# A change to a kernel

A Trainium2 kernel in Tile for eight cores. Each change is traced through the code before it is run; then its result is given, and at the end why.

## The inputs

From the reference program:

~~~python
D_MODEL = 1024
BATCH = 1
SEQ = 256
DEPTH = 2
GRID_W = 64
CTX_LEN = 256
M_HEADS = 4
M_HEAD_DIM = 128
M_WIDTH = M_HEADS * M_HEAD_DIM
M_CHUNK = 128
M_CONV = 5
MLA_HEADS = 8
MLA_Q_RANK = 256
MLA_KV_RANK = 128
MLA_NOPE = 64
MLA_ROPE = 32
MLA_V = 64
MLA_QK = MLA_NOPE + MLA_ROPE
G_HEADS = 8
G_KV_HEADS = 2
G_HEAD_DIM = 64
N_BRANCH = 3
BRANCH_W = 512
D_FF = 2816
Q_BLOCK = 128
ROPE_THETA = 10000.0
EPS = 1e-6
IN_SPLITS = (M_WIDTH, M_WIDTH, M_WIDTH, M_WIDTH, 4 * M_HEADS,
             MLA_Q_RANK, MLA_KV_RANK, MLA_ROPE,
             G_HEADS * G_HEAD_DIM, G_KV_HEADS * G_HEAD_DIM, G_KV_HEADS * G_HEAD_DIM,
             N_BRANCH * D_MODEL)
D_IN = sum(IN_SPLITS)
kernel_name = 'hybrid_mlstm_mla_gqa_prefix_block'
_drawn_inputs = setup_float32
def setup_float32(seed: int = 0) -> dict:
    key = jax.random.key(0)
    ks = jax.random.split(key, 24)
    f32 = jnp.float32
    D = D_MODEL
    def nrm(k, shape, scale):
        return jax.random.normal(k, shape, f32) * scale
    def gain(k, shape):
        return 1.0 + 0.02 * jax.random.normal(k, shape, f32)
    gk = jax.random.split(ks[8], 4)
    b_mgate = jnp.stack([
        nrm(gk[0], (DEPTH, M_HEADS), 0.1),
        jax.random.uniform(gk[1], (DEPTH, M_HEADS), f32, 3.0, 6.0),
        nrm(gk[2], (DEPTH, M_HEADS), 0.1),
        jax.random.uniform(gk[3], (DEPTH, M_HEADS), f32, 3.0, 6.0),
    ], axis=1)
    return {
        'x': nrm(ks[0], (BATCH, SEQ, D), 1.0),
        'c': nrm(ks[1], (BATCH, D), 1.0),
        'ctx': nrm(ks[2], (BATCH, CTX_LEN, D), 1.0),
        'c_ctx': nrm(ks[3], (D,), 1.0),
        'w_mod': nrm(ks[4], (DEPTH, D, 9 * D), 0.5 * D ** -0.5),
        'b_mod': nrm(ks[5], (DEPTH, 9 * D), 0.01),
        'g_norm': gain(ks[6], (DEPTH, 3, D)),
        'w_ffn_in': nrm(ks[7], (DEPTH, 2, D, 2 * D_FF), D ** -0.5),
        'w_ffn_out': nrm(ks[9], (DEPTH, 2, D_FF, D), D_FF ** -0.5),
        'w_in': nrm(ks[10], (DEPTH, D, D_IN), D ** -0.5),
        'b_mgate': b_mgate,
        'w_conv': nrm(ks[11], (DEPTH, M_CONV, 1, 2 * M_WIDTH), M_CONV ** -0.5),
        'g_mhead': gain(ks[12], (DEPTH, M_WIDTH)),
        'g_cq': gain(ks[13], (DEPTH, MLA_Q_RANK)),
        'g_ckv': gain(ks[14], (DEPTH, MLA_KV_RANK)),
        'w_uq': nrm(ks[15], (DEPTH, MLA_Q_RANK, MLA_HEADS * MLA_QK), MLA_Q_RANK ** -0.5),
        'w_ukv': nrm(ks[16], (DEPTH, MLA_KV_RANK, MLA_HEADS * (MLA_NOPE + MLA_V)), MLA_KV_RANK ** -0.5),
        'g_q_mla': gain(ks[17], (DEPTH, MLA_QK)),
        'g_k_mla': gain(ks[18], (DEPTH, MLA_QK)),
        'g_q_gqa': gain(ks[19], (DEPTH, G_HEAD_DIM)),
        'g_k_gqa': gain(ks[20], (DEPTH, G_HEAD_DIM)),
        'w_branch': nrm(ks[21], (DEPTH, N_BRANCH, BRANCH_W, D), BRANCH_W ** -0.5),
        'w_out': nrm(ks[22], (DEPTH, D, D), D ** -0.5),
    }
def setup_float32(seed=0):
    import zlib
    import numpy as np
    out = dict(_drawn_inputs(seed))
    spreads = {}
    factors = {'b_mod': 5.123,
     'g_norm': 8.0,
     'g_mhead': 44.571,
     'g_cq': 8.0,
     'g_ckv': 8.0,
     'g_q_mla': 8.0,
     'g_k_mla': 8.0,
     'g_q_gqa': 8.0,
     'g_k_gqa': 8.0}
    for name, (base, spread) in spreads.items():
        noise = np.random.default_rng([zlib.crc32(name.encode()), seed]).standard_normal(out[name].shape)
        drawn = base * np.exp(spread * noise) if base else spread * noise
        out[name] = __import__('jax').numpy.asarray(drawn.astype(out[name].dtype))
    for name, factor in factors.items():
        out[name] = (out[name] * factor).astype(out[name].dtype)
    return out
def setup_inputs():
    return {k: jnp.asarray(v).astype(jnp.bfloat16) for k, v in setup_float32(0).items()}
~~~

## The kernel

This version passes the check below. Parts that the changes do not touch are left out, as marked.

~~~python
import numpy as np
import concourse.bass as bass
from concourse import mybir
AF = mybir.ActivationFunctionType
ALU = mybir.AluOpType
AX = mybir.AxisListType
BF = mybir.dt.bfloat16
H = mybir.dt.float16
F32 = mybir.dt.float32
I32 = mybir.dt.int32
GRP = [list(range(8))]
EPS = 1e-6
ALL = ("core_a", "core_b", "hbm")
def input_shard_spec():
    return {
        "x": (None, ALL, None),
        "ctx": (None, ALL, None),
        "w_ffn_out": (None, None, ALL, None),
        "w_uq": (None, None, ALL),
        "w_ukv": (None, None, ALL),
        "w_branch": (None, None, None, ALL),
        "w_out": (None, ALL, None),
    }
def _tables():
# ... lines 25 to 29 left out
    def cs(inv):
        ang = np.concatenate([rows * inv, cols * inv], axis=-1)
        c, s = np.cos(ang), np.sin(ang)
        C = np.concatenate([c, c], -1)
        S = np.concatenate([-s, s], -1)
        return [a.reshape(2, 128, -1).transpose(1, 0, 2).reshape(128, -1) for a in (C, S)]
    i = np.arange(128)
    ident = np.eye(128)
    up = (i[:, None] <= i[None, :]).astype(np.float32)
    lo = (i[:, None] >= i[None, :]).astype(np.float32)
    gC, gS = cs(inv_g)
    mC, mS = cs(inv_m)
    const = np.concatenate([ident, up, lo, gC, gS, mC, mS], axis=1).astype(np.float32)
    mask = np.zeros((2, 128, 2, 2, 128), np.float32)
    for p in range(2):
        for j in range(2):
            s = 128 * j + i[:, None]
            q = 128 * p + i[None, :]
            mask[p, :, 0, j, :] = s <= q
            mask[p, :, 1, j, :] = s >= q
    return const, mask.reshape(2, 128, 512)
def kernel(tc, ins, outs):
    nc = tc.nc
    PE, SP = nc.tensor, nc.sync
    clk = dict(PE=25.8, V=25.8, A=25.8, G=25.8, t=25.8, last="PE", start=25.8, table="e")
    SWITCH = {AF.Ln: "l", AF.Exp: "e", AF.Tanh: "e"}
    def spend(e, cost):
        if e == "PE":
            s = max(clk["PE"], clk["start"])
        else:
            s = max(clk[e], clk["t"] + (0.2 if clk["last"] != e else 0.08))
        clk[e] = s + cost
        if e == "G" and 0.7 < cost < 0.75:
            return
        clk["t"] = max(clk["t"], clk[e]) if e == "PE" else clk[e]
        clk["last"] = e
    def size(ap):
        return int(np.prod(ap.shape[1:]))
    def half(*aps):
        return all(mybir.dt.size(x.dtype) == 2 and "PSUM" not in str(type(x.tensor)) for x in aps if hasattr(x, "dtype"))
    class Engine:
        def __init__(self, eng, name):
            self.eng, self.name = eng, name
        def __getattr__(self, op):
# ... lines 74 to 76 left out
            def call(*a, **k):
# ... lines 78 to 86 left out
                elif self.name == "A":
                    c = 0.05 + n * 0.00083
                    if op == "activation":
                        want = SWITCH.get(a[2])
                        if want and want != clk["table"]:
                            clk["table"] = want
                            c += 1.28
                else:
                    c = 0.05 + n * (0.0053 if op == "tensor_scalar" else 0.0021)
                    if len(a) > 3 and a[3] == ALU.pow:
                        c = 0.33 + 0.164 * n
                spend(self.name, c)
                return r
            return call
    V, A, G = Engine(nc.vector, "V"), Engine(nc.scalar, "A"), Engine(nc.gpsimd, "G")
    from contextlib import ExitStack
    es = ExitStack()
    with es:
        cst = es.enter_context(tc.sbuf_pool(name="cst", bufs=1))
        wm = es.enter_context(tc.sbuf_pool(name="wm", bufs=1))
        wf = es.enter_context(tc.sbuf_pool(name="wf", bufs=2))
        wi = es.enter_context(tc.sbuf_pool(name="wi", bufs=1))
        act = es.enter_context(tc.sbuf_pool(name="act", bufs=2))
        act1 = es.enter_context(tc.sbuf_pool(name="act1", bufs=1))
        att = es.enter_context(tc.sbuf_pool(name="att", bufs=4))
        xch = es.enter_context(tc.sbuf_pool(name="xch", bufs=1))
        pools = [
            (96, es.enter_context(tc.sbuf_pool(name="t0", bufs=2)), None),
            (512, es.enter_context(tc.sbuf_pool(name="t512", bufs=8)), "t512"),
            (1024, es.enter_context(tc.sbuf_pool(name="t1k", bufs=6)), "t1k"),
            (2048, es.enter_context(tc.sbuf_pool(name="t2k", bufs=5)), "t2k"),
        ]
        class tmp:
            @staticmethod
            def tile(shape, dt, name):
                n = int(np.prod(shape[1:])) * mybir.dt.size(dt)
                for lim, pool, tag in pools:
                    if n <= lim:
                        return pool.tile(shape, dt, name=name, tag=tag or name)
                raise ValueError(name)
        psA = es.enter_context(tc.psum_pool(name="psA", bufs=6))
        psS = es.enter_context(tc.psum_pool(name="psS", bufs=2))
        def PA(shape, dt=F32):
            return psA.tile(shape, dt, name="pa", tag="pa")
        def PB(shape, dt=F32):
            return psA.tile(shape, dt, name="pa", tag="pa")
        def PS(shape, dt=F32):
            return psS.tile(shape, dt, name="pss", tag="pss")
        last = {}
        def TT(out, a, b, op):
            last["V"] = V.tensor_tensor(out, a, b, op)
        def STT(out, a, s, b, op0, op1):
            last["V"] = V.scalar_tensor_tensor(out, a, s, b, op0, op1)
        def TS(out, a, s1, s2, op0, op1=None):
            if op1 is None:
                V.tensor_scalar(out, a, s1, None, op0)
            else:
                V.tensor_scalar(out, a, s1, s2, op0, op1)
        ev = {}
        def mm(out, l, r, start, stop):
            n = size(r) * 0.00051 * (4 if r.dtype == F32 else 1)
            spend("PE", max(0.027, n))
            PE.matmul(out, l, r, start=start, stop=stop)
        def S(lat=0.0, needs=(), hold=0, want=1, **sets):
            return lat, needs, sets, hold, want
        def tr(out, i, ident_):
            spend("PE", 0.107)
            PE.transpose(out, i, ident_)
        def bcast(dst, src, stream, **kw):
            with tc.collective(replica_groups=GRP, shared_outs=[dst], sems=1, stream=stream) as cc:
                (s,) = cc.sems
                inc = cc.remote_dma_broadcast_einops(dst, src, remote_sem=s, **kw)
                cc.wait_inc(s, inc, acquire=[dst])
        def allgather(dst, src, stream):
            bcast(dst, src, stream, repeat="R p f -> S p R f")
        def gather_tok(dst, src, stream):
            bcast(dst[:].rearrange("p k (r t) -> p k r t", r=8), src[:], stream, repeat="R p k t -> S p k R t")
        def alltoall(dst, src, stream):
            bcast(dst, src, stream, rearrange="R p S f -> S p R f")
        def rsqrt(v, shape, nm):
            y = tmp.tile(shape, F32, name="rq_y" + nm)
            G.tensor_tensor(y[:], v, nhalf[0 : shape[0], 0 : shape[1]], ALU.pow)
            return y[:]
        DC, DR = mybir.DependencyClass, mybir.DependencyReason
        bulk = []
        pace = [900 << 10]
        def load(out, in_, depth=None):
            i = SP.dma_start(out=out, in_=in_)
            n = int(np.prod(out.shape)) * mybir.dt.size(out.dtype)
            depth = pace[0] if depth is None else depth
            if depth:
                fly = 0
                for e, m in reversed(bulk):
                    fly += m
                    if fly > depth:
                        tc.add_manual_dep(i.ins, e, mybir.DependencyInfo(DC.Sync, DR.DATA), reason="paced load")
                        break
            bulk.append((i.ins.name, n))
# ... lines 185 to 193 left out
        NT = tab_np.shape[1]
        pg = G.partition_id()
        p_g = pg % 2
        p_p = PE.partition_id() % 2
        xt = [tmp.tile([32, 1024], BF, name="xt%d" % s) for s in range(2)]
        cv = cst.tile([128, 2, 8], BF, name="cv")
        SP.dma_start(out=cv[:, 0, :], in_=ins["c_ctx"][:].rearrange("(p k) -> p k", k=8))
        A.dma_start(out=cv[:, 1, :], in_=ins["c"][0, :].rearrange("(p k) -> p k", k=8))
        wm01 = wm.tile([128, 8, 256], BF, name="wm01")
# ... lines 203 to 207 left out
        tab = cst.tile([128, NT], F32, name="tab")
# ... lines 209 to 211 left out
        prow = cst.tile([48, 128], BF, name="prow")
        SP.dma_start(out=prow[:], in_=ins["g_norm"][:].rearrange("l n (t c) -> (l n t) c", c=128))
        brow = cst.tile([72, 2, 128], BF, name="brow")
        SP.dma_start(out=brow[:], in_=ins["b_mod"][:].rearrange("l (t c) -> t l c", c=128))
        def load_ffn(l, f, depth=None):
            w1 = wf.tile([128, 8, 2, 352], BF, name="w1")
            w2 = wf.tile([128, 3, 1024], BF, name="w2")
# ... lines 219 to 237 left out
        idb = cst.tile([128, 128], BF, name="idb")
        V.tensor_copy(idb[:], ident)
        idh = cst.tile([128, 128], H, name="idh")
        V.tensor_copy(idh[:], ident)
        onesf = cst.tile([128, 128], F32, name="onesf")
        V.memset(onesf[:], 1.0)
        nhalf = cst.tile([128, 4], F32, name="nhalf")
        V.memset(nhalf[:], -0.5)
        def bconst(val, nm):
            t = cst.tile([128, 128], BF, name=nm)
            V.memset(t[:], val)
            return t
# ... lines 250 to 252 left out
        wm28 = wm.tile([128, 8, 1152], BF, name="wmb", tag="wmb")
# ... lines 254 to 258 left out
        sv = cst.tile([128, 8, 2], H, name="sv")
        thc = cst.tile([128, 2, 8], F32, name="thc")
# ... lines 261 to 263 left out
        for s in range(2):
            ps = PS([128, 8, 32], BF)
            for k in range(8):
                PE.transpose(ps[:, k, :], xt[s][:, 128 * k : 128 * k + 128], idb[0:32, 0:32])
            xs = cst.tile([128, 8, 32], F32, name="x%d" % s)
            V.tensor_copy(xs[:], ps[:])
            x.append(xs)
        def mod_mm(wt, n, nm):
            ps = PS([128, n, 2])
            for i in range(n):
                for k in range(8):
                    mm(ps[:, i, :], wt(k, i), sv[:, k, :], k == 0, k == 7)
            o = cst.tile([128, n * 2], F32, name="mo" + nm)
            TS(o[:], ps[:].rearrange("p i s -> p (i s)"), 0.5, None, ALU.mult)
            d = cst.tile([128, 8, n * 2], F32, name="md" + nm)
            allgather(d[:], o[:], "m")
            return d
        mods = {}
        pt = PS([128, 48], BF)
        PE.transpose(pt[:], prow[:], idb[0:48, 0:48])
        par = cst.tile([128, 48], F32, name="par")
        V.tensor_copy(par[:], pt[:])
        ptb = PS([128, 2, 72], BF)
        for l in range(2):
            PE.transpose(ptb[:, l, :], brow[:, l, :], idb[0:72, 0:72])
        bT = cst.tile([128, 2, 72], F32, name="bT")
        V.tensor_copy(bT[:], ptb[:])
        def finish_mods(l, j0, j1, view):
            n = j1 - j0
            full = cst.tile([128, n, 8, 2], F32, name="mf%d_%d" % (l, j0))
# ... lines 294 to 299 left out
            for j in range(j0, j1):
                v = full[:, j - j0]
                if j % 3 == 1:
                    o = cst.tile([128, 8, 2], F32, name="mA%d_%d" % (l, j))
# ... lines 304 to 306 left out
                elif j % 3 == 2:
                    o = cst.tile([128, 8, 2], F32, name="mG%d_%d" % (l, j))
# ... lines 309 to 314 left out
        def small_params():
            load(tab[:, 128:NT], tab_d[:, 128:NT])
            prow2 = cst.tile([26, 128], BF, name="prow2")
# ... lines 318 to 324 left out
            gm_q = cst.tile([128, 2, 2, 96], BF, name="gmq")
            gg_q = cst.tile([128, 2, 2, 64], BF, name="ggq")
# ... lines 327 to 329 left out
            gmh = cst.tile([128, 2, 128], BF, name="gmh")
            load(gmh[:], ins["g_mhead"][:, bass.ds(h_sp * 128, 128)].unsqueeze(0).to_broadcast([128, 2, 128]))
            bgr = cst.tile([128, 2, 4, 4], BF, name="bgr")
            load(bgr[:], ins["b_mgate"][:].unsqueeze(0).to_broadcast([128, 2, 4, 4]))
            maskf = tmp.tile([128, 512], F32, name="maskf")
            load(maskf[:], mask_d[bass.ds(pid % 2, 1), :, :].rearrange("o p f -> p (o f)"))
            return prow2, gm_q, gg_q, gmh, bgr, maskf
        def small_compute(prow2, bgr, maskf):
            bg = cst.tile([128, 2, 4], F32, name="bg")
            V.tensor_copy(bg[:].rearrange("p l (g o) -> p (l g) o", o=1), bgr[:].rearrange("p l g h -> p (l g) h")[:, :, bass.ds(h_v, 1)])
            maskb = cst.tile([128, 2, 2, 128], H, name="maskb")
            V.tensor_copy(maskb[:].rearrange("p a b c -> p (a b c)"), maskf[:])
            pt2 = PS([128, 26], BF)
            PE.transpose(pt2[:], prow2[:], idb[0:26, 0:26])
            par2 = cst.tile([128, 26], F32, name="par2")
            V.tensor_copy(par2[:], pt2[:])
            return bg, maskb, par2
        def load_mixer(l):
            W = {}
            wqk = wi.tile([128, 8, 2, 128], BF, name="wqk")
            wt = wi.tile([128, 8, 324], BF, name="wt")
            wg16 = wi.tile([128, 8, 16], BF, name="wg16")
            wo = wi.tile([128, 8, 128], BF, name="wo")
            wgt = wi.tile([128, 8, 3, 128], BF, name="wgt")
            wl = wi.tile([128, 8, 416], BF, name="wl")
            wbm = wi.tile([128, 4, 128], BF, name="wbm")
            wbag = wi.tile([128, 8, 128], BF, name="wbag")
            wout = wi.tile([128, 1024], BF, name="wout")
            wuq = wi.tile([128, 2, 96], BF, name="wuq")
            wukv = wi.tile([128, 128], BF, name="wukv")
            def col(out, off, n):
                load(out, ins["w_in"][l, :, bass.ds(off, n)].rearrange("(k p) c -> p k c", p=128))
# ... lines 362 to 379 left out
            dg = wi.tile([128, 2, 5, 128], BF, name="dg")
            W.update(wqk=wqk, wt=wt, wo=wo, wgt=wgt, wl=wl, wbm=wbm, wbag=wbag, wout=wout, wuq=wuq, wukv=wukv, dg=dg, wg16=wg16)
            return W
        def prep_mixer(l, W):
            V.tensor_copy(
                W["wt"][:, :, 192:196].unsqueeze(3),
                W["wg16"][:].rearrange("p k (g h) -> p k g h", g=4)[:, :, :, bass.ds(h_v, 1)],
            )
            for qk in range(2):
                for j in range(5):
                    c = 6 + 10 * qk + 5 * l + j
                    TS(W["dg"][:, qk, j, :], idb[:], SC[2][:, c : c + 1], None, ALU.mult)
        SN = ("c", "l")
        SC = []
        def tok_rsqrt(ps, n, nm):
            v = tmp.tile([32, n], F32, name="nv" + nm)
            TS(v[:], ps, EPS, None, ALU.add)
            r = rsqrt(v[:], [32, n], nm)
            return r
        def tok_bcast(r, n):
            pb = PS([128, n, 32])
            for i in range(n):
                mm(pb[:, i, :], r[:, i : i + 1].to_broadcast([32, 128]), ident[0:32, 0:32], True, True)
            return pb
        def norm_gen(s, Aj, Bj, out, key):
            xs = x[s]
            sq = tmp.tile([128, 8, 32], BF, name="sq")
            A.activation(sq[:], xs[:], AF.Square, scale=1.0 / 32)
            xa = tmp.tile([128, 8, 32], F32, name="xa")
# ... lines 409 to 416 left out
            t = tmp.tile([128, 8, 32], F32, name="nt")
            TT(t[:], xa[:], pb[:].to_broadcast([128, 8, 32]), ALU.mult)
            h = act.tile([128, 8, 32], H, name="h" + SN[s])
            TT(h[:], t[:], Bj[:, :, s : s + 1].to_broadcast([128, 8, 32]), ALU.add)
            hall = xch.tile([128, 8, 256], H, name="hall" + SN[s])
# ... lines 422 to 424 left out
        def trans_gen(s, src, gate, nxt, out, key):
            dst = xch.tile([128, 8, 256], H, name="rs" + SN[s], tag="yag" + SN[s])
            alltoall(dst[:], src[s][:], SN[s])
            yield S(2.9, needs=["mods%d" % gate[0]] + (["mods%d" % nxt[0]] if nxt else []))
            ps = PS([128, 8, 32])
            for r in range(8):
                mm(ps[:].rearrange("p k t -> p (k t)"), idh[:], dst[:, r, :], r == 0, r == 7)
            t = tmp.tile([128, 8, 32], F32, name="ru")
            TT(t[:], ps[:], mods[gate][:, :, s : s + 1].to_broadcast([128, 8, 32]), ALU.mult)
            TT(x[s][:], x[s][:], t[:], ALU.add)
            if nxt:
                yield from norm_gen(s, mods[nxt[0], nxt[1] + 1], mods[nxt[0], nxt[1]], out, key)
        def out_proj(s, lhs, n_k, rhs, out, key, act_evac):
            src = act.tile([128, 8, 8, 32], H, name="osrc")
            for d2 in range(4):
                ps = PA([128, 2, 256])
                for e in range(2):
                    for k in range(n_k):
                        mm(ps[:, e, :], lhs(k, 2 * d2 + e), rhs(k), k == 0, k == n_k - 1)
                o = src[:, :, 2 * d2 : 2 * d2 + 2, :].rearrange("p r e t -> p e r t")
                i = ps[:].rearrange("p e (r t) -> p e r t", r=8)
                if d2 in act_evac:
                    A.copy(o, i)
                else:
                    V.tensor_copy(o, i)
                if d2 < 3:
                    yield S()
            out[s] = src[:].rearrange("p r k t -> p r (k t)")
            yield S(**{"src" + key: 0.0})
        def silu_gen(m, key):
            M, ps, u = UP[key, m]
            th = tmp.tile([128, 256], F32, name="fth")
            A.activation(th[0:M], ps[0:M, 0, :], AF.Tanh, scale=0.5)
            yield S(0.1, hold=1, want=0)
            t1 = tmp.tile([128, 256], F32, name="ft1")
            STT(t1[0:M], th[0:M], 1.0, ps[0:M, 0, :], ALU.add, ALU.mult)
            STT(u[0:M, m, :], t1[0:M], 1.0 / 32, ps[0:M, 1, :], ALU.mult, ALU.mult)
            yield S(**{"fu%s%d" % (key, m): 0.0})
        UP = {}
        def ffn_gen(s, h, w, out, key):
            hall = h[s][1]
            w1, w2 = w1w2[w]
            u = act.tile([128, 3, 256], H, name="u")
            for m in range(3):
                M = 128 if m < 2 else 96
                ps = PA([128, 2, 256])
                for ab in range(2):
# ... lines 472 to 479 left out
                    if ab == 0:
                        yield S(hold=1, want=0)
                UP[key, m] = (M, ps, u)
                yield S(needs=["fu%s%d" % (key, i) for i in range(3)] if m == 2 else [], **{"fb%s%d" % (key, m): 0.0})
            def lhs(k, d):
                M = 128 if k < 2 else 96
                return w2[0:M, k, 128 * d : 128 * d + 128]
            yield from out_proj(s, lhs, 3, lambda k: u[0 : (128 if k < 2 else 96), k, :], out, key, (0, 1, 3))
        def latents_gen(l, s, hs, W, lat):
            h = hs[s][0]
            ps = PS([128, 4, 32])
            for m in range(4):
                M = 128 if m < 3 else 32
                for k in range(8):
                    mm(ps[0:M, m, :], W["wl"][:, k, 128 * m : 128 * m + M], h[:, k, :], k == 0, k == 7)
            sq = tmp.tile([128, 3, 32], BF, name="lsq")
            A.activation(sq[:, 0:2], ps[:, 0:2, :], AF.Square, scale=1.0 / 16)
            A.activation(sq[:, 2], ps[:, 2, :], AF.Square, scale=128 ** -0.5)
            lr = tmp.tile([128, 3, 32], F32, name="lr")
            A.copy(lr[:], ps[:, 0:3, :])
            lt = act1.tile([128, 4, 32], H, name="lt" + SN[s])
# ... lines 501 to 503 left out
            p2 = PS([32, 2])
            mm(p2[:, 0:1], sq[:, 0, :], onb[:, 0:1], True, False)
            mm(p2[:, 0:1], sq[:, 1, :], onb[:, 0:1], False, True)
            mm(p2[:, 1:2], sq[:, 2, :], onb[:, 0:1], True, True)
            rt = tok_rsqrt(p2[:], 2, "l")
            yield S(0.1)
# ... lines 510 to 513 left out
            lall = xch.tile([128, 4, 256], H, name="lall" + SN[s])
            gather_tok(lall, lt, SN[s])
            lat[s] = lall
            yield S(**{"lall%d%d" % (l, s): 2.3})
        CQ = 0.25 * 128 ** -0.5
        def qk_gen(l, s, hs, W, queries, R):
            zp = act.tile([128, 2, 260], H, name="zp")
# ... lines 521 to 534 left out
            th = tmp.tile([128, 2, 256], F32, name="cth")
            A.activation(th[:, lo:2, :], pc[:, lo:2, :], AF.Tanh, scale=0.5)
            yield S(0.1, hold=1, want=0)
            kT = act1.tile([128, 256], H, name="kT" + SN[s])
            STT(kT[:], th[:, 1, :], 1.0, pc[:, 1, :], ALU.add, ALU.mult)
            R[s]["kT"] = kT
            if queries:
                qT = act1.tile([128, 128], H, name="qT" + SN[s])
# ... lines 543 to 545 left out
            yield S(**{"Q%d%d" % (l, s): 0.0})
        def tm_gen(l, s, hs, W, queries, R):
            v1 = act1.tile([128, 2, 129], H, name="v1" + SN[s])
            gv = act1.tile([128, 2, 64], H, name="gv" + SN[s])
            gt = act1.tile([128, 2, 4], F32, name="gt" + SN[s])
            V.memset(v1[:, :, 128:129], CQ)
            xn = act.tile([128, 2, 2, 64], F32, name="gxn")
            sq = tmp.tile([128, 2, 2, 64], F32, name="gsq")
            pts = []
            R[s].update(v1=v1, gv=gv, gt=gt)
            for t in range(2):
                pt_ = PA([128, 324])
                for k in range(8):
                    mm(pt_[:], hs[s][1][:, k, 128 * t : 128 * t + 128], W["wt"][:, k, :], k == 0, k == 7)
                A.activation(sq[:, t], pt_[:, 196:324].rearrange("p (a d) -> p a d", a=2), AF.Square, scale=0.125)
                TT(gt[:, t, :], pt_[:, 192:196], SC[0][:, l, :], ALU.add)
                A.activation(v1[:, t, 0:128], pt_[:, 0:128], AF.Copy, scale=CQ)
                V.tensor_copy(gv[:, t, :], pt_[:, 128:192])
                pts.append(pt_[:, 196:324])
                yield S(hold=1) if t == 0 else S(hold=2, want=0, **{"gt%d%d" % (l, s): 0.0})
            xb = yield from qk_norm(s, pts, sq, xn, gg_q[:, l], 64, 0, gC, gS, "g")
            yield S(0.1)
            R[s]["gq"], R[s]["gk"] = qk_T(s, xb, 64, "g", queries)
            yield S(**{"g%d%d" % (l, s): 0.0})
        def qk_norm(s, pts, sq, xn, gain, d, o, Ct, St, nm):
            vs = tmp.tile([128, 4], F32, name="gvs" + nm)
            V.tensor_reduce(vs[:], sq[:].rearrange("p t a d -> p (t a) d"), AX.X, ALU.add)
            v = tmp.tile([128, 4], F32, name="gvv" + nm)
            TS(v[:], vs[:], EPS, None, ALU.add)
            r = rsqrt(v[:], [128, 4], nm)
            yield S(0.1, hold=2, want=0)
            xb = act.tile([128, 2, 2, d], H, name=nm + "xb")
            dst = xb if s == 0 else xn
            for t in range(2):
                for a in range(2):
                    STT(dst[:, t, a, :], pts[t][:, d * a : d * a + d], r[:, 2 * t + a : 2 * t + a + 1], gain[:, a, :], ALU.mult, ALU.mult)
            n = d - o
            if s == 1:
                hf = n // 2
                t1 = tmp.tile([128, 2, 2, n], F32, name=nm + "r1")
                t2 = tmp.tile([128, 2, 2, n], F32, name=nm + "r2")
                for t in range(2):
                    Cb = Ct[:, t, :].unsqueeze(1).to_broadcast([128, 2, n])
                    TT(t1[:, t], xn[:, t, :, o:d], Cb, ALU.mult)
                    TT(t2[:, t, :, 0:hf], xn[:, t, :, o + hf : d], St[:, t, 0:hf].unsqueeze(1).to_broadcast([128, 2, hf]), ALU.mult)
                    TT(t2[:, t, :, hf:n], xn[:, t, :, o : o + hf], St[:, t, hf:n].unsqueeze(1).to_broadcast([128, 2, hf]), ALU.mult)
                TT(xb[:, :, :, o:d], t1[:], t2[:], ALU.add)
                if o:
                    A.copy(xb[:, :, :, 0:o], xn[:, :, :, 0:o])
            return xb
        def qk_T(s, xb, d, nm, queries):
            ps = PB([128, 2, 256], H)
            lo = 0 if queries else 1
            for a in range(lo, 2):
                for t in range(2):
                    tr(ps[0:d, a, 128 * t : 128 * t + 128], xb[:, t, a, :], idh[:])
            qkT = act1.tile([128, 2, 256], H, name=nm + "qkT" + SN[s])
            A.copy(qkT[0:d, lo:2], ps[0:d, lo:2])
            return qkT[0:d, 0, :], qkT[0:d, 1, :]
        def mla_gen(l, s, lat, W, queries, R):
            lall = lat[s]
            xn = act.tile([128, 2, 2, 96], F32, name="mxn")
            sq = tmp.tile([128, 2, 2, 96], F32, name="msq")
            mv = act1.tile([128, 2, 64], H, name="mv" + SN[s])
            pts = []
            for t in range(2):
                ps = PB([128, 256])
                def L(c, n=128):
                    return lall[0:n, c, 128 * t : 128 * t + 128]
                mm(ps[:, 0:96], L(0), W["wuq"][:, 0, :], True, False)
                mm(ps[:, 0:96], L(1), W["wuq"][:, 1, :], False, True)
                mm(ps[:, 96:160], L(2), W["wukv"][:, 0:64], True, True)
                mm(ps[:, 160:192], L(3, 32), idh[0:32, 0:32], True, True)
                mm(ps[:, 192:256], L(2), W["wukv"][:, 64:128], True, True)
                A.activation(sq[:, t], ps[:, 0:192].rearrange("p (a d) -> p a d", a=2), AF.Square, scale=96 ** -0.5)
                A.copy(mv[:, t, :], ps[:, 192:256])
# ... lines 622 to 627 left out
        def att_gen(l, s, hd, t, R, pTs):
# ... lines 629 to 634 left out
            for i, ks in enumerate(st):
                mm(ps[:, 256 * i : 256 * i + 256], q[:, 128 * t : 128 * t + 128], R[ks][hd + "k"], True, True)
            mx = tmp.tile([128, 1], F32, name="amx")
            V.reduce_max(mx[:], ps[:, 0:nk], AX.X)
            nm = tmp.tile([128, 1], F32, name="anm")
            TS(nm[:], mx[:], -scale, None, ALU.mult)
            pe = att.tile([128, 512], H, name="ape")
            sm = tmp.tile([128, 1], F32, name="asm")
            A.activation(pe[:, 0:nk], ps[:, 0:nk], AF.Exp, bias=nm[:], scale=scale, accum_out=sm[:])
            yield S(0.1, want=0)
            rc = tmp.tile([128, 1], F32, name="arc")
            V.reciprocal(rc[:], sm[:])
            di = att.tile([128, 128], H, name="adi")
# ... lines 648 to 650 left out
            for j in range(nj):
                mm(pp[:, j, :], pe[:, 128 * j : 128 * j + 128], di[:], True, True)
            if (l, s, hd) not in pTs:
                pTs[l, s, hd] = act.tile([128, 4, 256], H, name="pT")
            A.copy(pTs[l, s, hd][:, 0:nj, 128 * t : 128 * t + 128], pp[:, 0:nj, :])
            yield S(**{"a%s%d%d%d" % (hd, t, l, s): 0.0})
        def av_gen(l, s, hd, R, ys, pTs):
            st = [0] if s == 0 else [0, 1]
            nj = 2 * len(st)
            pT = pTs[l, s, hd]
            lo = 64 if hd == "g" else 0
            po = PS([128, 256])
            for j in range(nj):
                mm(po[lo : lo + 64, :], R[st[j // 2]][hd + "v"][:, j % 2, :], pT[:, j, :], j == 0, j == nj - 1)
            yo, yag = ys[s][0][lo : lo + 64, 128:384], ys[s][2][lo : lo + 64]
            A.copy(yo, po[lo : lo + 64, :])
            allgather(yag, yo, SN[s])
            yield S(**{"y%s%d%d" % (hd, l, s): 2.3, "d%s%d%d" % (hd, l, s): 0.0})
        def mg_gen(l, s, R, gs):
            gt = R[s]["gt"]
            f = tmp.tile([128, 2, 2], F32, name="mg_f")
            fv = gt[:].rearrange("p t (d g) -> p g d t", g=2)
            ab = tmp.tile([128, 2, 2], F32, name="mg_ab")
            A.activation(ab[:], fv[:, 1], AF.Abs)
            ex = tmp.tile([128, 2, 2], F32, name="mg_ex")
            A.activation(ex[:], ab[:], AF.Exp, scale=-1.0)
            ln = tmp.tile([128, 2, 2], F32, name="mg_ln")
            A.activation(ln[:], ex[:], AF.Ln, bias=onesf[:, 0:1])
            yield S(0.1, needs=["ft%d0" % l] if s else [])
            prev = gs.get(s - 1)
            STT(f[:], fv[:, 1], 0.0, ln[:], ALU.min, ALU.subtract)
            pre = tmp.tile([128, 2, 2], F32, name="mg_pre")
# ... lines 683 to 688 left out
            ftot = act1.tile([128, 2], F32, name="ftot" + SN[s])
# ... lines 690 to 693 left out
            for d in range(2):
                mm(pb[:, d, :], upT if d == 0 else loT, f[:, d, :], True, False)
                mm(pb[:, d, :], onesf[:], pre[:, d, :], False, True)
            bb = act1.tile([128, 2, 2], F32, name="bb" + SN[s])
            V.tensor_copy(bb[:], pb[:])
            cc = act1.tile([128, 2, 2], F32, name="cc" + SN[s])
# ... lines 700 to 702 left out
            for d in range(2):
                for t in range(2):
                    mm(pr[:, d, 128 * t : 128 * t + 128], cc[:, d, t : t + 1].to_broadcast([128, 128]), ident, True, True)
            cr = tmp.tile([128, 2, 256], F32, name="mg_cr")
            A.copy(cr[:], pr[:])
            yield S(0.1, needs=["K%d0" % l] if s else [])
            M = xch.tile([128, 2, 256], F32, name="mM" + SN[s])
            i0 = 0.0 if prev is None else prev["M"][:, 0, 255:256]
# ... lines 711 to 716 left out
        def og_gen(l, s, hs, W, R):
# ... lines 718 to 720 left out
            to = tmp.tile([128, 128], F32, name="ml_to")
            A.activation(to[:], po[:], AF.Tanh, scale=0.5)
            yield S(0.1)
            sg = tmp.tile([128, 128], F32, name="ml_sg")
            TS(sg[:], to[:], 0.5, 0.5, ALU.mult, ALU.add)
            gg = act.tile([128, 128], F32, name="ml_gg")
# ... lines 727 to 729 left out
        def ml_gen(l, s, R, gs, hs, W, ys):
# ... lines 731 to 735 left out
            mo = tmp.tile([1, 2, 128], F32, name="ml_mo")
# ... lines 737 to 739 left out
            for d in range(2):
                mm(pm[:, d : d + 1], mo[:, d, :], onesf[0:1, 0:1], True, True)
            mc = tmp.tile([128, 2], F32, name="ml_mc")
            TT(mc[:].unsqueeze(2), pm[:].unsqueeze(2), g["b"][:, :, bass.ds(p_v, 1)], ALU.add)
            mn = tmp.tile([128, 2], F32, name="ml_mn")
            TS(mn[:], mc[:], -1.0, 80.0, ALU.mult, ALU.min)
            em = tmp.tile([128, 2], F32, name="ml_em")
            A.activation(em[:], mn[:], AF.Exp)
            pS = PB([128, 4, 128])
            for i, ks in enumerate(st):
                for t in range(2):
                    mm(pS[:, 2 * i + t, :], R[ks]["kT"][:, 128 * t : 128 * t + 128], qT[:], True, True)
            ATs, Es = [], []
            for d in range(2):
                D = tmp.tile([128, 4, 128], F32, name="ml_D")
# ... lines 755 to 760 left out
                E = tmp.tile([128, 4, 128], H, name="ml_E")
                A.activation(E[:, 0:nk], D[:, 0:nk], AF.Exp, scale=-1.0)
                Es.append(E)
            yield S(0.1, hold=1, want=0)
            for d in range(2):
                E = Es[d]
                TT(E[:, nk - 2 : nk], E[:, nk - 2 : nk], SC[1][:, d], ALU.mult)
                AT = att.tile([128, 4, 128], BF, name="ml_A")
# ... lines 769 to 773 left out
            for d in range(2):
                AT = ATs[d]
# ... lines 776 to 778 left out
                dn = tmp.tile([128, 1], F32, name="ml_dn")
                TS(dn[:], pn[:, 128:129], -1.0, em[:, d : d + 1], ALU.mult, ALU.max)
                TT(dn[:], dn[:], pn[:, 128:129], ALU.max)
                rc = tmp.tile([128, 1], F32, name="ml_rc")
                V.reciprocal(rc[:], dn[:])
                hh = tmp.tile([128, 128], F32, name="ml_h%d" % d)
# ... lines 785 to 791 left out
            sq = tmp.tile([128, 128], F32, name="ml_sq")
            vs = tmp.tile([128, 1], F32, name="ml_vs")
            A.activation(sq[:], hh[:], AF.Square, scale=128 ** -0.5, accum_out=vs[:])
            yield S(0.1)
            v = tmp.tile([128, 1], F32, name="ml_v")
            TS(v[:], vs[:], EPS, None, ALU.add)
            r = rsqrt(v[:], [128, 1], "h")
            yield S(0.1)
            y = tmp.tile([128, 128], H, name="ml_y")
            STT(y[:], hh[:], r, gg[:], ALU.mult, ALU.mult)
            yield S(0.1)
            pt_ = PS([128, 128], H)
            tr(pt_[:], y[:], idh[:])
            V.tensor_copy(ys[s][0][:, 0:128], pt_[:])
            allgather(ys[s][1][:], ys[s][0][:, 0:128], SN[s])
            yield S(**{"yM%d%d" % (l, s): 2.3})
        def gate_gen(l, s, hs, W, gth):
            for n in range(3):
                pg_ = PA([128, 256])
                for k in range(8):
                    mm(pg_[:], W["wgt"][:, k, n, :], hs[s][1][:, k, :], k == 0, k == 7)
                th = xch.tile([128, 256], F32, name="gth%d" % n + SN[s])
                A.activation(th[:], pg_[:], AF.Tanh, scale=0.5)
                gth[s, n] = th
                yield S(**({"G%d%d" % (l, s): 0.0} if n == 2 else {}))
        def merge_gen(l, s, W, ys, gth, src, key):
            acc = None
            for n in (2, 1, 0):
                pp = PA([128, 256])
                if n == 0:
                    for hh in range(4):
                        mm(pp[:].rearrange("p (r t) -> p r t", r=2), W["wbm"][:, hh, :], ys[s][1][:, 2 * hh : 2 * hh + 2, :], hh == 0, hh == 3)
                else:
                    lo = 0 if n == 1 else 64
                    for r in range(8):
                        mm(pp[:], W["wbag"][lo : lo + 64, r, :], ys[s][2][lo : lo + 64, r, :], r == 0, r == 7)
                pr = tmp.tile([128, 256], F32, name="mpr%d" % n)
                STT(pr[:], gth[s, n][:], 1.0, pp[:], ALU.add, ALU.mult)
                if acc is None:
                    acc = pr
                else:
                    nx = act.tile([128, 256], H, name="mT") if n == 0 else tmp.tile([128, 256], F32, name="mt01")
                    TT(nx[:], acc[:], pr[:], ALU.add)
                    acc = nx
                yield S(needs={2: ["ym%d%d" % (l, s)], 1: ["yM%d%d" % (l, s)], 0: []}[n])
            mT = acc
            yield from out_proj(s, lambda k, d: W["wout"][:, 128 * d : 128 * d + 128], 1, lambda k: mT[:], src, key, (0, 2))
        def run(g):
            for _ in g:
                pass
        active = []
        def add(prio, g, needs=(), at=0.0, high=False, after=False, want=1):
            active.append(dict(prio=prio, f=g, g=None, needs=list(needs), ready=at, hold=0, want=want))
        def step(a):
            from contextlib import nullcontext
            start = max(clk["PE"], when(a))
            clk["start"] = clk["t"] = when(a)
            clk["last"] = "PE"
            if a["g"] is None:
                a["g"] = a["f"]()
                if a["prio"] == 20:
                    a["prio"] = 19
            try:
                lat, needs, sets, a["hold"], a["want"] = next(a["g"])
            except StopIteration:
                active.remove(a)
                return
            end = clk["t"]
            a["ready"], a["needs"] = end + lat, list(needs)
            for k, d in sets.items():
                ev[k] = end + d
                if k.startswith("fb"):
                    for b in active:
                        if k in b["needs"]:
                            b["hold"] = 1
        def when(a):
            if a["want"] and a["want"] > 6 - sum(b["hold"] for b in active):
                return None
            if any(n not in ev for n in a["needs"]):
                return None
            return max([a["ready"]] + [ev[n] for n in a["needs"]])
        def pick(c):
            return (max(when(c), clk["PE"]), c["prio"])
        def drive():
            while active:
                c = [pick(a) + (i,) for i, a in enumerate(active) if when(a) is not None]
                assert c, [(a["needs"], a["prio"]) for a in active]
                step(active[min(c)[2]])
        def until(k):
            while not all(n in ev for n in k):
                c = [pick(a) + (i,) for i, a in enumerate(active) if when(a) is not None]
                assert c, [(a["needs"], a["prio"]) for a in active]
                step(active[min(c)[2]])
        def mod_gen(wt, n, nm, l, j0, j1):
            d = mod_mm(wt, n, nm)
            yield S(2.5)
            finish_mods(l, j0, j1, d[:].rearrange("p r (i s) -> p (r i) s", s=2))
            yield S(**{"mods%d" % l: 0.0})
        def load_gen(f):
            f()
            yield S()
        HS = [{} for _ in range(6)]
        SRC = [{} for _ in range(6)]
        R = [{0: {}, 1: {}} for _ in range(2)]
        LAT, GS, GTH, YS = ([{}, {}] for _ in range(4))
        W, PT = {}, {}
        def add_mixer(l, st):
            E = lambda *k: ["%s%d%d" % (n, l, s) for n, s in k]
            for s in range(2):
# ... lines 901 to 905 left out
                add(6 + pq, lambda s=s, q=q: qk_gen(l, s, HS[st], W[l], q, R[l]), h)
                add(1 + pq, lambda s=s: mg_gen(l, s, R[l], GS[l]), E(("gt", s)), high=True)
                add(2 + pq, lambda s=s, q=q: mla_gen(l, s, LAT[l], W[l], q, R[l]), ["lall%d%d" % (l, s)], want=2)
                if q:
                    src_ = act1.tile([128, 384], H, name="ys" + SN[s])
                    ym = xch.tile([128, 8, 128], H, name="ym" + SN[s])
                    yag = xch.tile([128, 8, 256], H, name="yag" + SN[s])
                    YS[l][s] = (src_, ym, yag)
                    ss = range(s + 1)
                    add(30 + pr, lambda s=s: gate_gen(l, s, HS[st], W[l], GTH[l]), h)
                    add(8 + pr, lambda s=s: ml_gen(l, s, R[l], GS[l], HS[st], W[l], YS[l]), E(*[(n, i) for i in ss for n in ("K", "Q", "gt")]) + E(("og", s)), high=True)
                    add(12 + pr, lambda s=s: og_gen(l, s, HS[st], W[l], R[l]), h)
                    for hd in "gm":
                        for t in range(2):
# ... lines 920 to 923 left out
                            )
                        add(9 + pr, lambda s=s, hd=hd: av_gen(l, s, hd, R[l], YS[l], PT), E(("a%s0" % hd, s), ("a%s1" % hd, s)), want=0)
                    add(1 + pr, lambda s=s: merge_gen(l, s, W[l], YS[l], GTH[l], SRC[st], "%d%d" % (st, s)), E(("G", s), ("yg", s)))
        def add_ffn(st, w, s, more=()):
            key = "%d%d" % (st, s)
            add(20, lambda: ffn_gen(s, HS[st], w, SRC[st], key), ["hall" + key] + list(more))
            for m in range(3):
                add(17, lambda m=m: silu_gen(m, key), ["fb%s%d" % (key, m)], want=0)
        def add_trans(st, s, gate, nxt):
            k = "%d%d" % (st, s)
            add(0, lambda: trans_gen(s, SRC[st], gate, nxt, HS[st + 1] if nxt else None, "%d%d" % (st + 1, s)), ["src" + k], high=True)
        PEO = tc.manual_schedule(engines={mybir.EngineType.PE, mybir.EngineType.DVE, mybir.EngineType.Activation})
        with PEO:
# ... lines 937 to 947 left out
            def prep0():
                SC.extend(small_compute(prow2, bgr, maskf))
                yield S()
                prep_mixer(0, W[0])
                yield S(prep0=0.0)
            def prep1():
                prep_mixer(1, W[1])
                yield S(prep1=0.0)
            add(18, prep0, ["src01"])
            add_mixer(0, 1)
            wm1 = wm.tile([128, 8, 1152], BF, name="wmb2", tag="wmb")
            def load_wm1():
                for kh in range(8):
                    load(
                        wm1[:, kh : kh + 1, :],
                        ins["w_mod"][1, :, bass.ds(pid * 1152, 1152)].rearrange("(p k) c -> p k c", k=8)[:, kh : kh + 1, :],
                    )
            def load_w10():
                w1w2[1, 0] = load_ffn(1, 0)
            load_w10()
            add(35, lambda: load_gen(load_wm1), ["G00"], want=0)
            add(19, lambda: mod_gen(lambda k, i: wm1[:, k, 128 * i : 128 * i + 128], 9, "c", 1, 0, 9), ["src11"], want=0)
            for s in range(2):
                add_trans(1, s, (0, 5), (0, 6))
                add_ffn(2, (0, 1), s)
                add_trans(2, s, (0, 8), (1, 0))
                add_ffn(3, (1, 0), s)
                add_trans(3, s, (1, 2), (1, 3))
            def loads1():
                W[1] = load_mixer(1)
                yield S(W1=20.0)
            def loads2():
                w1w2[1, 1] = load_ffn(1, 1)
                yield S(W11=8.0)
            add(0, loads1, ["src10", "src11"], want=0)
            add(2, prep1, ["src30", "hall31", "W1"], want=0)
            add_mixer(1, 4)
            add(0, loads2, ["src31"], want=0)
            add_trans(4, 1, (1, 5), (1, 6))
            add_ffn(5, (1, 1), 1, ["W11"])
            add_trans(5, 1, (1, 8), None)
            drive()
        xo = tmp.tile([128, 8, 32], BF, name="xo")
        V.tensor_copy(xo[:], x[1][:])
        pso = PS([32, 8, 128], BF)
        for k in range(8):
            PE.transpose(pso[:, k, :], xo[:, k, :], idb[:])
        ot = tmp.tile([32, 1024], BF, name="ot")
        V.tensor_copy(ot[:], pso[:].rearrange("p k c -> p (k c)"))
        fin = wm.tile([32, 8, 1024], BF, name="fin", tag="wmb")
        allgather(fin[:], ot[:], "l")
        SP.dma_start(out=outs[0][0].rearrange("(r i) d -> i r d", i=32), in_=fin[:])
~~~

## The check

Each version is built for the chip and then run in the instruction-level simulator with its race detector on. The run must end, and the outputs must be finite and agree with the reference within bounds. A version can fail by a data race, a semaphore race, a deadlock, NaN or inf, wrong values, a read of memory that it has not written, or a refusal by the build. The simulator fills memory that was never written with NaN and refuses most reads of bytes that still belong to an earlier tile. Tile gives a tile its slot at its first write; tiles of one tag take their slots in the order in which the code first writes them, while other ready work may be reordered; a deadlock over slots is found when the kernel is built.

## Change 1, to the kernel above

~~~diff
--- before.py
+++ after.py
@@ -48,6 +48,21 @@
             mask[p, :, 0, j, :] = s <= q
             mask[p, :, 1, j, :] = s >= q
     return const, mask.reshape(2, 128, 512)
+ORDER = [
+    1, 1, 6, 2, 1, 2, 1, 6, 3, 6, 6, 6, 3, 7, 7, 8, 1, 8, 1, 4, 4, 0, 1, 1, 6, 9, 1, 1, 9, 6, 6, 6, 5, 6, 0, 10,
+    5, 11, 10, 5, 11, 10, 5, 10, 12, 27, 12, 13, 27, 13, 12, 27, 15, 28, 28, 16, 13, 28, 16, 31, 13, 19, 17, 17,
+    30, 17, 29, 28, 13, 16, 29, 15, 30, 15, 28, 20, 30, 15, 19, 30, 20, 20, 29, 15, 35, 36, 21, 32, 32, 36, 30,
+    34, 36, 34, 14, 31, 14, 21, 21, 35, 35, 31, 14, 18, 37, 18, 38, 39, 22, 32, 33, 33, 24, 23, 41, 23, 33, 26,
+    23, 33, 38, 24, 38, 39, 39, 42, 18, 24, 18, 33, 25, 18, 40, 33, 18, 33, 33, 18, 18, 26, 41, 26, 41, 26, 26,
+    41, 41, 26, 26, 44, 41, 41, 55, 43, 44, 55, 44, 66, 55, 55, 44, 56, 43, 56, 57, 57, 56, 56, 56, 56, 59, 59,
+    58, 58, 45, 45, 46, 46, 45, 45, 47, 45, 45, 47, 48, 48, 45, 45, 45, 45, 49, 56, 56, 56, 56, 49, 60, 49, 60,
+    49, 60, 60, 50, 50, 50, 61, 51, 51, 50, 52, 52, 50, 50, 53, 53, 61, 61, 61, 63, 63, 61, 61, 62, 62, 64, 50,
+    64, 50, 61, 50, 50, 54, 67, 61, 61, 61, 65, 54, 65, 54, 65, 54, 65, 68, 73, 88, 68, 69, 69, 73, 80, 74, 74,
+    73, 68, 76, 78, 75, 74, 70, 69, 74, 77, 72, 69, 75, 70, 70, 74, 71, 78, 69, 71, 78, 76, 71, 76, 71, 77, 71,
+    76, 82, 81, 77, 76, 81, 81, 72, 72, 82, 82, 75, 83, 80, 79, 79, 84, 85, 84, 84, 85, 85, 86, 79, 79, 79, 79,
+    87, 79, 79, 87, 87, 87, 87, 87, 87, 89, 89, 89, 89, 90, 90, 90, 90, 90, 90, 91, 91, 92, 92, 93, 93, 90, 90,
+    90, 90, 94, 94,
+]
 def kernel(tc, ins, outs):
     nc = tc.nc
     PE, SP = nc.tensor, nc.sync
@@ -111,7 +126,7 @@
         att = es.enter_context(tc.sbuf_pool(name="att", bufs=4))
         xch = es.enter_context(tc.sbuf_pool(name="xch", bufs=1))
         pools = [
-            (96, es.enter_context(tc.sbuf_pool(name="t0", bufs=2)), None),
+            (96, es.enter_context(tc.sbuf_pool(name="t0", bufs=4)), None),
             (512, es.enter_context(tc.sbuf_pool(name="t512", bufs=8)), "t512"),
             (1024, es.enter_context(tc.sbuf_pool(name="t1k", bufs=6)), "t1k"),
             (2048, es.enter_context(tc.sbuf_pool(name="t2k", bufs=5)), "t2k"),
@@ -147,8 +162,8 @@
             n = size(r) * 0.00051 * (4 if r.dtype == F32 else 1)
             spend("PE", max(0.027, n))
             PE.matmul(out, l, r, start=start, stop=stop)
-        def S(lat=0.0, needs=(), hold=0, want=1, **sets):
-            return lat, needs, sets, hold, want
+        def S(lat=0.0, needs=(), hold=0, want=1, pe=False, **sets):
+            return lat, needs, sets, hold, want, pe
         def tr(out, i, ident_):
             spend("PE", 0.107)
             PE.transpose(out, i, ident_)
@@ -448,7 +463,7 @@
                 else:
                     V.tensor_copy(o, i)
                 if d2 < 3:
-                    yield S()
+                    yield S(pe=True)
             out[s] = src[:].rearrange("p r k t -> p r (k t)")
             yield S(**{"src" + key: 0.0})
         def silu_gen(m, key):
@@ -562,7 +577,7 @@
                 A.activation(v1[:, t, 0:128], pt_[:, 0:128], AF.Copy, scale=CQ)
                 V.tensor_copy(gv[:, t, :], pt_[:, 128:192])
                 pts.append(pt_[:, 196:324])
-                yield S(hold=1) if t == 0 else S(hold=2, want=0, **{"gt%d%d" % (l, s): 0.0})
+                yield S(hold=1, pe=True) if t == 0 else S(hold=2, want=0, **{"gt%d%d" % (l, s): 0.0})
             xb = yield from qk_norm(s, pts, sq, xn, gg_q[:, l], 64, 0, gC, gS, "g")
             yield S(0.1)
             R[s]["gq"], R[s]["gk"] = qk_T(s, xb, 64, "g", queries)
@@ -813,7 +828,7 @@
                 th = xch.tile([128, 256], F32, name="gth%d" % n + SN[s])
                 A.activation(th[:], pg_[:], AF.Tanh, scale=0.5)
                 gth[s, n] = th
-                yield S(**({"G%d%d" % (l, s): 0.0} if n == 2 else {}))
+                yield S(pe=True, **({"G%d%d" % (l, s): 0.0} if n == 2 else {}))
         def merge_gen(l, s, W, ys, gth, src, key):
             acc = None
             for n in (2, 1, 0):
@@ -852,12 +867,12 @@
                 if a["prio"] == 20:
                     a["prio"] = 19
             try:
-                lat, needs, sets, a["hold"], a["want"] = next(a["g"])
+                lat, needs, sets, a["hold"], a["want"], pe = next(a["g"])
             except StopIteration:
                 active.remove(a)
                 return
             end = clk["t"]
-            a["ready"], a["needs"] = end + lat, list(needs)
+            a["ready"], a["needs"] = (clk["PE"] if pe else end) + lat, list(needs)
             for k, d in sets.items():
                 ev[k] = end + d
                 if k.startswith("fb"):
@@ -872,6 +887,12 @@
             return max([a["ready"]] + [ev[n] for n in a["needs"]])
         def pick(c):
             return (max(when(c), clk["PE"]), c["prio"])
+        def replay(order):
+            gens = {}
+            for i in order:
+                if i not in gens:
+                    gens[i] = active[i]["f"]()
+                next(gens[i], None)
         def drive():
             while active:
                 c = [pick(a) + (i,) for i, a in enumerate(active) if when(a) is not None]
@@ -986,7 +1007,7 @@
             add_trans(4, 1, (1, 5), (1, 6))
             add_ffn(5, (1, 1), 1, ["W11"])
             add_trans(5, 1, (1, 8), None)
-            drive()
+            replay(ORDER)
         xo = tmp.tile([128, 8, 32], BF, name="xo")
         V.tensor_copy(xo[:], x[1][:])
         pso = PS([32, 8, 128], BF)
~~~

### Trace

**Step 1. The diff, hunk by hunk.**
- `ORDER`: a constant list of indices 0 to 94.
- Pool `t0`: 2 slots per name become 4, for tiles of at most 96 bytes.
- `S` returns a sixth value `pe`. `out_proj`, `tm_gen` and `gate_gen` pass `pe=True`.
- `step` unpacks six values and uses `clk["PE"]` for readiness.
- `replay(order)`: creates each generator by `active[i]["f"]()` at first mention and advances it.
- `replay(ORDER)` replaces `drive()`. No instruction's operands change. What changes is the order of emission, and so the PE, DVE and Activation order under `manual_schedule`.

**Step 2. Do the indices name the intended generators?**
From `add(18, prep0, ...)` on, the printed adds are as follows.
- prep0: 1.
- Mixer 0: 15 per stream. This is qk, mg, mla, gate, ml, og, four att, two av and merge (13), plus latents and tm.
- wm1 load and mod: 2.
- The stream loop: 2 × 11.
- loads1 and prep1: 2.
- Mixer 1: 5 + 15.
- loads2, trans, ffn with 3 silu, and trans: 7.

The sum is 1+30+2+22+2+20+7 = 84. `ORDER` needs 95, so 11 must come earlier. Two ffn (4 each), two trans and one mod make 11. Those adds, and the latents and tm adds, are in lines left out; the count fits. The map is then:
- 0 mod, 1 ffn, 2–4 silu, 5 trans, 6–10 the same for stream 1, 11 prep0.
- 12–26 and 27–41 mixer 0.
- 42 wm1, 43 mod, 44–54 and 55–65 the streams, 66 loads1, 67 prep1.
- 68–72 and 73–87 mixer 1, 88 loads2, 89–94 the end.

**Step 3. Could a generator already have been started by `until`, so that `replay` restarts it?**
A removal would shift the indices. Index 1 appears ten times, and `ffn_gen` has 3×2+4 = 10 yields from its beginning, so it has not been advanced. The fit closes this as far as print allows.

**Step 4. Is every generator run to its end?** `replay` would not show a shortage.
- tm: 13, 28, 69 and 74 appear 5 times each, for yields t0, t1, norm, 0.1 and final.
- merge: 26, 41 and 87 appear 7 times, which is 3+4.
- gate: 17, 32 and 78 appear 3 times.
- trans with a next norm: 5, 10, 44, 55, 49, 60, 54, 65 and 89 appear 4 times. 94, without `nxt`, appears 2 times: the second runs the last `TT(x[s][:], ...)`.
- mod 0 and 43 appear twice. silu twice each. 11 twice. 42, 66, 67 and 88 once, which runs the whole body before the single yield.
- ml: 18, 33 and 79 appear 8 times each. mg: 5 each. att: 3 each. qk, mla and latents: 3 each. og: 2. Some of their yields are left out, but the counts agree across every instance.

**Step 5. Are producers emitted before consumers?**
First trip: `1, 1, 6, 2, 1, 2, 1`. The second advance of 1 sets `UP[key, 0]`, then 2 reads it. 4,4 writes `u` block 2 before the seventh advance of 1 reads it in `out_proj`. 5 begins after the tenth advance. 0's second advance precedes 5's second, so `mods` exist.

Middle: 15 and 30 alternate, and 15's fifth, which produces `M`, precedes 30's fifth. 18 begins after 14's third, 15's fifth and 19's second; 33 after 30's fifth and 34's second. 22 and 37 precede 26(1) and 41(1), which read the g rows of `yag` (n = 2, lo = 64). 25 and 40 precede 26(2) and 41(2). Both ml end (18, 18) before 26(3) reads `ys[s][1]`.

66 follows 26(7) and 41(7), so the single-slot `wi` tiles are done. 42 precedes 43. For 61: 63,63 runs after 61(4), 62,62 and 64 before 61(7). 67 follows 66 and precedes 69 and 74.

Last: 88 precedes 90; 90 runs six times, 91–93 twice each, then 90 four times, then 94. For layer 1, 71(2) precedes 76(2) and 71(5) precedes 76(5).

**Step 6. Can PSUM slots in `psA` (6) be overfilled, as `replay` ignores `hold`?**
Layer 0: 13 holds 2, 28 holds 2, 16(1) adds 2: six. 13(3) and 28(3) only reach the norm yield. 16(2) frees 2, 31(1) takes 2: six. 13(4) frees 2 before 17(1) needs any. 28(4) frees two more. 31's pair stays until 31(2) in the fourth row, leaving four for gates, qk and att.

Layer 1: 69 and 74 hold 4. 74(4) frees 2, 77(1) and 72(1) bring six, 69(4) frees 2. 75(2) and 70(2) hold one each: six, and 70(3) frees one before 74(5). ffn 90 holds three. The limit is met and not passed; hidden parts of qk and att cannot be checked.

**Step 7. Are shared temporaries overheld, now that order differs?**
- `asm` is written in an att's first advance and read in its second. 38, 39, 24 and 23 all make their first before any makes its second: four live. Two slots would block the Activation behind a DVE read that is later in order. The new `bufs=4` holds them.
- `ape` in `att` also has four live, with 4 slots.
- `pT` (2 slots): g0 by 20(3), g1 by 36(3); both readers 22 and 37 come before 23(3) and 38(3) write the next two.
- `t1k` (6): 18's two `ml_E` tiles, 33's two and 41's `mpr2` make five. 33(3) can drop its pair before 26(1) adds one.
- `t2k` (5): 75's `cth` lives through 70's `cth` and the two `mg_cr`: four.
- `osrc` (2): one per stream, each consumed by the trans that precedes the next ffn's `out_proj`.

**Step 8. Single-slot exchange buffers.**
`rs` and `yag` share a tag. 44 follows 26(7) and 55 follows 41(7), so the readers of `yag` come first. `hall` is rewritten in the norms of 44 and 55, after gates 17, 32 and og 19, 34. `wmb` is refilled by 42 after mod 0. Data waits remain Tile's, so the new order leaves no access unordered.

**Step 9. Syntax and space.**
All calls of `S` return six values, and only `step` unpacks them. `pe` cannot collide with an event name in use. The extra `t0` slots are two tiles of at most 96 bytes per small name, a few KiB; the full total cannot be formed.

**Step 10. Weighing.**
No fault is found. The riskiest place is the four att generators live together, where `asm` would block the build with two slots. The line `tc.sbuf_pool(name="t0", bufs=4)` closes it. What remains is a slot deadlock in unseen lines. The forecast is a pass.

Verdict before the run: it passes the check (chance of passing: 86 in 100).

### Result

The version passed the check.

## Why change 1 passed

A near version deadlocked:

~~~text
concourse.bass_interp.DeadlockException: Deadlock detected!
Tile asm_1493 (needed by I-1494, InstActivation from kernel.py::93) is waiting for a slot of tag 'asm' (without tag= or offset=, a tile's tag is its name) of pool 't0' (bufs=2); all of that tag's slots are held by asm_1425, asm_1435.
Tile wbm_1897 (needed by I-1917, InstDMACopy from kernel.py::189) is waiting for a slot of tag 'wbm' (without tag= or offset=, a tile's tag is its name) of pool 'wi' (bufs=1); all of that tag's slots are held by wbm_331.
If the tiles on a line above must be live at the same time, raise bufs= for their tag or give some of them another tag.
[cut]
~~~

From that version to this one:

~~~diff
--- before.py
+++ after.py
@@ -127,5 +127,5 @@
         xch = es.enter_context(tc.sbuf_pool(name="xch", bufs=1))
         pools = [
-            (96, es.enter_context(tc.sbuf_pool(name="t0", bufs=2)), None),
+            (96, es.enter_context(tc.sbuf_pool(name="t0", bufs=4)), None),
             (512, es.enter_context(tc.sbuf_pool(name="t512", bufs=8)), "t512"),
             (1024, es.enter_context(tc.sbuf_pool(name="t1k", bufs=6)), "t1k"),
~~~

The change fixes the emission order through `replay(ORDER)`, and `replay` never reads a generator's `hold`, `want` or `needs`. PE, DVE and Activation follow that order under `manual_schedule`, so an instruction that waits for a slot holds back all that follows it on its engine.

The first tag that the message names is `asm`. The Exp activation writes it through `accum_out=sm[:]`. It is read by `V.reciprocal(rc[:], sm[:])` only after `yield S(0.1, want=0)`, in a later advance. By the mapping from indices to generators, `ORDER` runs `35, 36, 21` as three first advances before any of them continues. Later 38, 39, 24 and 23 all start before 23 continues, so four are live.

With `bufs=2` the message has `asm_1493` waiting while `asm_1425` and `asm_1435` hold both slots; these are likely 24 against 38 and 39. The names are 10 apart and then 58 apart; 21 directly follows 36, while 22, 32, 33 and 33 lie between 39 and 24. On DVE the reciprocal of 23 comes before those of 38 and 39. It waits for 23's Exp, which stands behind 24's blocked Exp on Activation, so no slot is released. At 35, 36, 21 two slots should suffice, because the next reciprocal in order, 36's, does not wait for 21's Exp. The `wbm_1897` line is likely a consequence: the layer 0 readers that would release `wbm_331` come later still.

The line `tc.sbuf_pool(name="t0", bufs=4)` covers the four. Three slots would still fall short at the later group (not run). The rule, that a tile waits until a slot of its tag is free, comes from the message.

On a chip. No chip run of this version is shown, and a pass in the simulator leaves that open.

The trace in hindsight. The forecast was right. Step 7 decided it: it named `asm`, counted four live and cited `bufs=4`. The near version's message confirms the tag and that two slots are too few, and the spacing of its names fits the group that Step 7 chose.

Step 7 has one false count: "75's `cth` lives through 70's `cth` and the two `mg_cr`: four". 70's `cth` is last read in 70(3), before 71 starts, so at most three of these are live together.

Step 2's eleven earlier entries, Step 3 and the hidden yields of Step 4 rested on left-out lines. So did the `psA` counts for qk and att in Step 6. The pass settles that no slot deadlock hides there and that the indices lead to a correct result.

To carry over. When a scheduler that limits live tiles is replaced by a fixed emission order, count for each tag how many tiles lie between first write and last read at the worst point of that order, and compare the count with `bufs`.
